# A change to a kernel

A Trainium2 kernel in Tile. Each change is traced through the code before it is run; then its result is given, and at the end why.

## The inputs

From the reference program:

~~~python
D_MODEL = 1024
BATCH = 1
SEQ = 256
DEPTH = 2
DEC_BATCH = 8
DEC_SEQ = 4
PAST_LEN = 2048
PAGE_SIZE = 128
HEAD_DIM = 64
A_WIDTH = D_MODEL // 2
N_HEADS = A_WIDTH // HEAD_DIM
DECAY_LORA = max(32, int(round(1.8 * D_MODEL ** 0.5 / 32)) * 32)
AAA_LORA = max(32, int(round(1.8 * D_MODEL ** 0.5 / 32)) * 32)
GATE_LORA = max(32, int(round(0.6 * D_MODEL ** 0.8 / 32)) * 32)
A_PROJ = 3 * A_WIDTH + DECAY_LORA + AAA_LORA + GATE_LORA
A_SPLITS = (A_WIDTH, 2 * A_WIDTH, 3 * A_WIDTH, 3 * A_WIDTH + DECAY_LORA, 3 * A_WIDTH + DECAY_LORA + AAA_LORA)
GN_EPS = 64e-5
POOL_WINDOWS = (2, 4, 8, 16)
N_POOL_GROUPS = len(POOL_WINDOWS)
B_WIDTH = D_MODEL // 2
POOL_GW = B_WIDTH // N_POOL_GROUPS
POOL_HIST = max(POOL_WINDOWS) - 1
P_TOTAL = A_PROJ + B_WIDTH
D_FF = 256 * ((8 * D_MODEL // 3 + 255) // 256)
N_SUB = 3
NORM_EPS = 1e-6
kernel_name = "rwkv7_pool_gated_hybrid_step"
_drawn_inputs = setup_inputs
def setup_inputs(seed: int = 0) -> dict:
    key = jax.random.key(seed)
    ks = iter(jax.random.split(key, 48))
    def nrm(shape, scale):
        return jax.random.normal(next(ks), shape, jnp.float32) * scale
    D = D_MODEL
    return {
        "x_prompt": nrm((BATCH, SEQ, D), 1.0),
        "x_sample": nrm((DEC_BATCH, DEC_SEQ, D), 1.0),
        "state_wkv": nrm((DEPTH, DEC_BATCH, N_HEADS, HEAD_DIM, HEAD_DIM), 0.3),
        "state_shift": nrm((DEPTH, DEC_BATCH, 1, A_PROJ), 1.0),
        "state_pool": nrm((DEPTH, DEC_BATCH, POOL_HIST, B_WIDTH), 1.0),
        "c_prompt": nrm((BATCH, D), 1.0),
        "c_sample": nrm((DEC_BATCH, D), 1.0),
        "norm_g": 1.0 + nrm((DEPTH, N_SUB, D), 0.05),
        "w_mod": nrm((DEPTH, D, 3 * N_SUB * D), 0.5 * D ** -0.5),
        "b_mod": nrm((DEPTH, 3 * N_SUB * D), 0.02),
        "w_ffn_in": nrm((DEPTH, 2, D, 2 * D_FF), D ** -0.5),
        "w_ffn_out": nrm((DEPTH, 2, D_FF, D), D_FF ** -0.5),
        "w_in": nrm((DEPTH, D, P_TOTAL), D ** -0.5),
        "mu_shift": jax.random.uniform(next(ks), (DEPTH, A_PROJ), jnp.float32),
        "w0": -1.0 + nrm((DEPTH, A_WIDTH), 1.0),
        "w2": nrm((DEPTH, DECAY_LORA, A_WIDTH), DECAY_LORA ** -0.5),
        "a0": nrm((DEPTH, A_WIDTH), 0.5),
        "a2": nrm((DEPTH, AAA_LORA, A_WIDTH), AAA_LORA ** -0.5),
        "g2": nrm((DEPTH, GATE_LORA, A_WIDTH), GATE_LORA ** -0.5),
        "k_k": 0.85 + nrm((DEPTH, A_WIDTH), 0.05),
        "k_a": 1.0 + nrm((DEPTH, A_WIDTH), 0.05),
        "r_k": nrm((DEPTH, N_HEADS, HEAD_DIM), 0.1),
        "ln_x_w": 1.0 + nrm((DEPTH, A_WIDTH), 0.05),
        "ln_x_b": nrm((DEPTH, A_WIDTH), 0.02),
        "w_pool": nrm((DEPTH, N_POOL_GROUPS, POOL_GW, POOL_GW), POOL_GW ** -0.5),
        "pool_scale": 1.0 + nrm((DEPTH, B_WIDTH), 0.1),
        "w_br_a": nrm((DEPTH, A_WIDTH, D), A_WIDTH ** -0.5),
        "w_br_b": nrm((DEPTH, B_WIDTH, D), B_WIDTH ** -0.5),
        "w_gate": nrm((DEPTH, D, 2 * D), D ** -0.5),
        "b_gate": nrm((DEPTH, 2 * D), 0.02),
        "w_out": nrm((DEPTH, D, D), D ** -0.5),
        "final_g": 1.0 + nrm((D,), 0.05),
    }
def setup_inputs(seed=0):
    import zlib
    import numpy as np
    out = dict(_drawn_inputs(seed))
    spreads = {}
    factors = {'ln_x_w': 8.0, 'ln_x_b': 21.539, 'b_gate': 8.0, 'pool_scale': 2.992}
    for name, (base, spread) in spreads.items():
        noise = np.random.default_rng([zlib.crc32(name.encode()), seed]).standard_normal(out[name].shape)
        drawn = base * np.exp(spread * noise) if base else spread * noise
        out[name] = __import__('jax').numpy.asarray(drawn.astype(out[name].dtype))
    for name, factor in factors.items():
        out[name] = (out[name] * factor).astype(out[name].dtype)
    return out
~~~

## The kernel

This version passes the check below. Parts that the changes do not touch are left out, as marked.

~~~python
import math
from contextlib import ExitStack
import numpy as np
import concourse.bass as bass
import concourse.tile as tile
from concourse import mybir
F32 = mybir.dt.float32
F32R = mybir.dt.float32r
AF = mybir.ActivationFunctionType
ALU = mybir.AluOpType
AX = mybir.AxisListType
PSUM = bass.MemoryType.PSUM
P = 128
D = 1024
KD = 8
TP = 256
NB = 8
TS = 4
NS = NB * TS
NT = TP + NS
DEPTH = 2
H = 8
HP = 4
CH = 64
NCH = TP // CH
DFF = 2816
KF = DFF // P
A_PROJ = 1824
NPA = 15
HIST = 15
WINDOWS = (2, 4, 8, 16)
PEXT = HIST + TP + NB * (HIST + TS)
SEXT = 1 + TP + NB * (TS + 1)
NC9 = 1 + NB
GN_EPS = 64e-5
NORM_EPS = 1e-6
C_DECAY = math.exp(-0.5)
IN_TILES = (
    [("la", 12)] + [("k", 4 + i) for i in range(4)] + [("r", i) for i in range(4)]
    + [("v", 8 + i) for i in range(4)] + [("gl", 13), ("gl", 14)]
    + [("pool", 15 + i) for i in range(4)]
)
SLOT = 16
STRIP = 8
def ffn_order(l, f):
    o = [("fi", l, f, m, k) for k in range(KD) for m in (0, KF, 1, KF + 1)]
    for j in range(2, KF):
        for m in (j, KF + j):
            o += [("fi", l, f, m, k) for k in range(KD)]
    o += [("fo", l, f, m, k) for m in range(KD) for k in range(KF)]
    return o
def mixer_order(l):
    o = [("in", l, 0, m, k) for k in range(KD) for m in range(4)]
    o += [("in", l, 0, m, k) for m in range(4, len(IN_TILES)) for k in range(KD)]
    for m in range(KD):
        o += [("ga", l, 0, KD + m, k) for k in range(KD)]
        o += [("bb", l, 0, m, k) for k in range(4)]
    o += [("ga", l, 0, m, k) for m in range(KD) for k in range(KD)]
    o += [("ba", l, 0, m, k) for m in range(KD) for k in range(4)]
    for h in range(2):
        o += [("wo", l, 0, m, k) for k in range(KD) for m in range(4 * h, 4 * h + 4)]
    return o
def weight_order():
    o = []
    for l in range(DEPTH):
        o += ffn_order(l, 0) + mixer_order(l) + ffn_order(l, 1)
    return o
PARAMS = [("norm_g", 24), ("b_mod", 72), ("mu", 15), ("w0", 4), ("a0", 4), ("k_k", 4), ("k_a", 4),
# ... lines 69 to 73 left out
NPAR = _o
CONSTS = [("ident", 128), ("bones", 128), ("cm", 128), ("ones", 128), ("hsel", 32), ("hb", 512),
# ... lines 76 to 81 left out
NCST = _o
def make_consts():
    c = np.zeros((P, NCST), np.float32)
    def put(name, a):
        o, w = COFF[name]
        c[: a.shape[0], o:o + w] = a.reshape(a.shape[0], w)
    p = np.arange(P)
    put("ident", np.eye(P, dtype=np.float32))
    same = (p[:, None] // 64 == p[None, :] // 64).astype(np.float32)
    put("bones", same)
    put("cm", np.eye(P, dtype=np.float32) - same / 64.0)
# ... lines 93 to 101 left out
    s, t = p % 64, np.arange(64)
    put("maskp", np.stack([s[:, None] < t, s[:, None] <= t], 1).astype(np.float32))
    s, t = p % 32, np.arange(32)
    blk = s[:, None] // TS == t // TS
    put("masks", np.stack([blk & (s[:, None] < t), blk & (s[:, None] <= t)], 1).astype(np.float32))
    put("bmask", ((p % 32)[:, None] // TS == np.arange(NB)).astype(np.float32))
    put("id32", ((p % 32)[:, None] == np.arange(32)).astype(np.float32))
    put("sel", ((p % 32)[:, None] == np.arange(NC9)).astype(np.float32))
    sc = np.ones(NT, np.float32)
    sc[0:TP:CH] = 0.0
# ... lines 112 to 115 left out
    put("eps", np.full((P, 1), NORM_EPS, np.float32))
    put("gneps", np.full((P, 1), GN_EPS, np.float32))
    return c
class Kernel:
    def __init__(self, ctx, tc, io):
        self.ctx, self.tc, self.nc, self.io = ctx, tc, tc.nc, io
        self.order = weight_order()
        self.wpos = 0
        self.nstrips = len(self.order) // STRIP
        self.raw, self.hl = {}, {}
        self.next_slot, self.next_split = 0, 0
        self.psn = 0
        self.fill = []
    def pool(self, name, bufs=1, **kw):
        return self.ctx.enter_context(self.tc.tile_pool(name=name, bufs=bufs, **kw))
    def load_slot(self):
        s = self.next_slot
        if s * SLOT >= len(self.order):
            return
        t = self.p_raw.tile([P, SLOT * P], F32, tag="raw", name=f"raw{s}")
        self.nc.sync.dma_start(out=t, in_=self.io["wflat"][s])
        self.raw[s] = t
        self.next_slot += 1
    def split_strip(self):
        j = self.next_split
        if j >= self.nstrips:
            return
        s, o = divmod(j * STRIP, SLOT)
        while self.next_slot <= s:
            self.load_slot()
        src = self.raw[s][:, o * P:(o + STRIP) * P]
        wh = self.p_hl.tile([P, STRIP * P], F32R, tag="wh", name=f"wh{j}")
        wl = self.p_hl.tile([P, STRIP * P], F32R, tag="wl", name=f"wl{j}")
        self.nc.scalar.copy(wh, src)
        self.nc.vector.tensor_tensor(out=wl, in0=src, in1=wh.bitcast(F32), op=ALU.subtract)
        self.hl[j] = (wh, wl)
        self.next_split += 1
        if o + STRIP == SLOT:
            del self.raw[s]
            self.load_slot()
    def weight(self, key):
        assert self.order[self.wpos] == key, (self.order[self.wpos], key)
        j, o = divmod(self.wpos, STRIP)
        while self.next_split <= min(j + self.AHEAD, self.nstrips - 1):
            self.split_strip()
        for x in [x for x in self.hl if x < j]:
            del self.hl[x]
        self.wpos += 1
        wh, wl = self.hl[j]
        return wh[:, o * P:(o + 1) * P], wl[:, o * P:(o + 1) * P]
    def mm3(self, ps, key, xh, xl, start, stop):
        wh, wl = self.weight(key)
        mm = self.nc.tensor.matmul
        mm(ps, wh, xh, start=start, stop=False)
        mm(ps, wh, xl, start=False, stop=False)
        mm(ps, wl, xh, start=False, stop=stop)
    def ps_mm(self):
        return self.p_mm.tile([P, 512], F32, tag="mm", name="psmm")
    def ps_wk(self):
        return self.p_wk.tile([P, 512], F32, tag="wk", name="pswk")
    def ps_any(self):
        self.psn += 1
        return self.ps_mm() if self.psn % 2 else self.ps_wk()
    def cst(self, name, rows=P):
        o, w = COFF[name]
        return self.consts[:rows, o:o + w]
    def par(self, l, name, i=None):
        o, w = POFF[name]
        if i is None:
            return self.params[l][:, o:o + w]
        return self.params[l][:, o + i:o + i + 1]
    def run_fill(self, n=1):
        for _ in range(n):
            while self.fill:
                try:
                    next(self.fill[0])
                    break
                except StopIteration:
                    self.fill.pop(0)
            else:
                return
    def drain_fill(self):
        while self.fill:
            self.run_fill()
    def load_mod(self, l, nb):
        t = []
        for h in range(2):
            m = self.p_raw.tile([P, 4, 512], F32, tag="raw", name=f"modw{l}_{nb}_{h}")
            self.nc.sync.dma_start(out=m, in_=self.io["wmod"][l, nb, h])
            t.append(m)
        return t
    def mod_rows(self, l, nb):
        nc = self.nc
        w = self.load_mod(l, nb)
        ps = self.ps_mm()
        for k in range(KD):
            q = k % 4
            nc.tensor.matmul(ps[32 * q:32 * q + 32, :], self.csilu[:, k, :], w[k // 4][:, k % 4, :],
                             start=(k < 4), stop=(k >= 4))
        rows = self.p_rows.tile([P, 512], F32, tag="rows", name="rows")
        nc.vector.tensor_copy(rows, ps)
        return rows
    def mod_cols(self, l, nb, rows):
        nc = self.nc
        ps = self.ps_mm()
        for j in range(4):
            nc.tensor.matmul(ps[:, 9 * j:9 * j + 9], rows[:, 128 * j:128 * j + 128], self.cst("sel"),
                             start=True, stop=True)
        o = POFF["b_mod"][0] + 4 * nb
        nc.vector.tensor_tensor(
            out=self.mod[l][:, 4 * nb:4 * nb + 4, :], in0=ps[:, 0:36].rearrange("p (j c) -> p j c", j=4),
            in1=self.params[l][:, o:o + 4].unsqueeze(2).to_broadcast([P, 4, NC9]), op=ALU.add)
        if nb % 2 == 0:
            return
        slot = nb // 2
        m = self.mod[l][:, 8 * slot:8 * slot + 8, :]
        if slot in (1, 4, 7):
            g = self.par(l, "norm_g")[:, 8 * (slot // 3):8 * (slot // 3) + 8]
            nc.vector.scalar_tensor_tensor(
                out=m, in0=m, scalar=1.0, in1=g.unsqueeze(2).to_broadcast([P, 8, NC9]),
                op0=ALU.add, op1=ALU.mult)
        elif slot in (2, 8):
            nc.vector.tensor_scalar(m, m, 0.5, None, op0=ALU.mult)
    def mod_stream(self, l, blocks):
        prev = None
        for nb in blocks:
            rows = self.mod_rows(l, nb)
            yield
            if prev is not None:
                self.mod_cols(l, *prev)
                yield
            prev = (nb, rows)
        self.mod_cols(l, *prev)
        yield
    def square(self, k):
        nc = self.nc
        x = self.x[:, k, :]
        if k == 0:
            self.ss = self.p_nrm.tile([P, NT], F32, tag="ss", name="ss")
            nc.gpsimd.tensor_tensor(out=self.ss, in0=x, in1=x, op=ALU.mult)
        elif k < KD - 1:
            t = self.p_nrm.tile([P, NT], F32, tag="sq", name="sq")
            nc.gpsimd.tensor_tensor(out=t, in0=x, in1=x, op=ALU.mult)
            nc.gpsimd.tensor_tensor(out=self.ss, in0=self.ss, in1=t, op=ALU.add)
        else:
            self.sq7 = self.p_nrm.tile([P, NT], F32, tag="sq7", name="sq7")
            nc.scalar.activation(out=self.sq7, in_=x, func=AF.Square)
    def rstd(self):
        nc = self.nc
        ps = self.ps_any()
        nc.tensor.matmul(ps[:, :NT], self.cst("ones"), self.ss, start=True, stop=False)
        nc.tensor.matmul(ps[:, :NT], self.cst("ones"), self.sq7, start=False, stop=True)
        r = self.p_nrm.tile([P, NT], F32, tag="rstd", name="rstd")
        nc.scalar.activation(out=r, in_=ps[:, :NT], func=AF.Sqrt, scale=1.0 / D, bias=self.cst("eps"))
        nc.vector.reciprocal(out=r, in_=r)
        return r
    def bc(self, m):
        return m[:, 1:NC9].unsqueeze(2).to_broadcast([P, NB, TS])
    def smp(self, ap):
        return ap.rearrange("p (b t) -> p b t", b=NB)
    def modnorm(self, l, sub):
        nc = self.nc
        r = self.rstd()
        uh = self.p_u.tile([P, KD, NT], F32R, tag="uh", name="uh")
        ul = self.p_u.tile([P, KD, NT], F32R, tag="ul", name="ul")
        for k in range(KD):
            sh = self.mod[l][:, 8 * (3 * sub) + k, :]
            g1 = self.mod[l][:, 8 * (3 * sub + 1) + k, :]
            t = self.p_nrm.tile([P, NT], F32, tag="xn", name="xn", bufs=2)
# ... lines 285 to 293 left out
    def split(self, src, hi, lo):
        self.nc.scalar.copy(hi, src)
        self.nc.vector.tensor_tensor(out=lo, in0=src, in1=hi.bitcast(F32), op=ALU.subtract)
    def residual(self, l, slot, m, ps):
        nc = self.nc
        x = self.x[:, m, :]
        g = self.mod[l][:, 8 * slot + m, :]
        nc.vector.scalar_tensor_tensor(out=x[:, :TP], in0=ps[:, :TP], scalar=g[:, 0:1], in1=x[:, :TP],
                                       op0=ALU.mult, op1=ALU.add)
        t = self.p_nrm.tile([P, NS], F32, tag="rs", name="rs", bufs=2)
        nc.vector.tensor_tensor(out=self.smp(t), in0=self.smp(ps[:, TP:NT]), in1=self.bc(g), op=ALU.mult)
        nc.vector.tensor_tensor(out=x[:, TP:], in0=x[:, TP:], in1=t, op=ALU.add)
        self.square(m)
    def ffn(self, l, f, nfill):
        nc = self.nc
        uh, ul = self.modnorm(l, 0 if f == 0 else 2)
        with self.tc.tile_pool(name=f"ffn{l}{f}", bufs=1) as ph:
            hh = ph.tile([P, KF, NT], F32R, tag="hh", name="hh")
            hl = ph.tile([P, KF, NT], F32R, tag="hlo", name="hl")
            def gated(j, pg, pu):
                s = ph.tile([P, NT], F32, tag="sg", name="sg", bufs=2)
                nc.scalar.activation(out=s, in_=pg[:, :NT], func=AF.Silu)
                h = ph.tile([P, NT], F32, tag="h", name="h", bufs=2)
                nc.vector.tensor_tensor(out=h, in0=s, in1=pu[:, :NT], op=ALU.mult)
                self.split(h, hh[:, j, :], hl[:, j, :])
            first = [self.ps_any() for _ in range(4)]
            for k in range(KD):
                for i, m in enumerate((0, KF, 1, KF + 1)):
                    self.mm3(first[i][:, :NT], ("fi", l, f, m, k), uh[:, k, :], ul[:, k, :], k == 0, k == KD - 1)
            gated(0, first[0], first[1])
# ... lines 324 to 332 left out
            for m in range(KD):
                ps = self.ps_any()
                for k in range(KF):
                    self.mm3(ps[:, :NT], ("fo", l, f, m, k), hh[:, k, :], hl[:, k, :], k == 0, k == KF - 1)
                self.residual(l, 2 if f == 0 else 8, m, ps)
            self.run_fill(nfill)
    def mixer(self, l):
        nc = self.nc
        tc = self.tc
        V, S, G, T = nc.vector, nc.scalar, nc.gpsimd, nc.tensor
        uh, ul = self.modnorm(l, 1)
        es = ExitStack()
        pl = es.enter_context(tc.tile_pool(name=f"mx{l}", bufs=1))
        def f4(name):
            return pl.tile([P, HP, NT], F32, tag=name, name=name)
        AR = pl.tile([P, HP, NCH, 2, CH], F32, tag="AR", name="AR")
        ARs = pl.tile([P, HP, 2, NS], F32, tag="ARs", name="ARs")
        BKs = pl.tile([P, HP, 2, NS], F32, tag="BKs", name="BKs")
        xk, xv, aa, bv, ex = f4("xk"), f4("xv"), f4("aa"), f4("bv"), f4("ex")
        sgl = pl.tile([P, 2, NT], F32, tag="sgl", name="sgl")
        gam = pl.tile([P, HP, NCH + NB], F32, tag="gam", name="gam")
        t2 = pl.tile([P, KD, NT], F32, tag="t2", name="t2")
        gA = pl.tile([P, KD, NT], F32, tag="gA", name="gA")
        shs = pl.tile([P, NPA, NB], F32, tag="shs", name="shs")
        sho = pl.tile([P, NPA, NC9], F32, tag="sho", name="sho")
        mu1 = pl.tile([P, NPA], F32, tag="mu1", name="mu1")
        ka1 = pl.tile([P, HP], F32, tag="ka1", name="ka1")
        nc.scalar.dma_start(out=shs, in_=self.io["shift"][l])
        V.tensor_scalar(mu1, self.par(l, "mu"), -1.0, 1.0, op0=ALU.mult, op1=ALU.add)
        V.tensor_scalar(ka1, self.par(l, "k_a"), -1.0, 1.0, op0=ALU.mult, op1=ALU.add)
        pe_cm = tc.tile_pool(name=f"mxe{l}", bufs=1)
        pe = pe_cm.__enter__()
        def e4(name):
            return pe.tile([P, HP, NT], F32, tag=name, name=name)
        xr, sig, cs, ep, en = e4("xr"), e4("sig"), e4("cs"), e4("ep"), e4("en")
        lora = pe.tile([P, 512], F32, tag="lora", name="lora")
        wpl = pe.tile([P, 4, P], F32, tag="wpl", name="wpl")
        nc.scalar.dma_start(out=lora, in_=self.io["lora"][l])
        nc.scalar.dma_start(out=wpl, in_=self.io["wpool"][l])
        xla = pe.tile([P, NT], F32, tag="xla", name="xla")
        th = pe.tile([64, NT], F32, tag="th", name="th")
        poolo = pe.tile([P, 4, NC9, HIST], F32, tag="poolo", name="poolo")
        def shifted(i, ps, dst):
            ext = pe.tile([P, SEXT], F32, tag="ext", name="ext", bufs=3)
# ... lines 377 to 389 left out
        def pooled(g, ps):
            w = WINDOWS[g]
            px = pe.tile([P, PEXT], F32, tag="px", name="px", bufs=2)
            pxs = px[:, HIST + TP:].rearrange("p (b t) -> p b t", b=NB)
            G.memset(px[:, 0:HIST], 0.0)
            nc.scalar.dma_start(out=poolo[:, g, 1:, :], in_=self.io["poolh"][l][:, g])
            G.tensor_copy(pxs[:, :, 0:HIST], poolo[:, g, 1:, :])
            S.copy(px[:, HIST:HIST + TP], ps[:, :TP])
            S.copy(pxs[:, :, HIST:], self.smp(ps[:, TP:NT]))
            cur, d = px, 1
            while d < w:
                nx = pe.tile([P, PEXT], F32, tag="pw", name="pw", bufs=2)
# ... lines 402 to 404 left out
            dd = pe.tile([P, NT], F32, tag="dd", name="dd", bufs=2)
# ... lines 406 to 416 left out
        def pool_out(g, dd):
            ps = self.ps_mm()
            T.matmul(ps[:, :NT], wpl[:, g, :], dd, start=True, stop=True)
            yb = pe.tile([P, NT], F32, tag="yb", name="yb", bufs=2)
            S.activation(out=yb, in_=ps[:, :NT], func=AF.Copy, scale=self.par(l, "pool_scale", g))
            self.split(yb, ybh[:, g, :], ybl[:, g, :])
        def lora_mm(which):
            for j in range(4):
                ps = self.ps_wk()
                rows = slice(0, 64) if which == "w" else slice(64, 128)
                rhs = th if which == "w" else xla[64:128, :]
                T.matmul(ps[:, :NT], lora[rows, 128 * j:128 * j + 128], rhs, start=True, stop=True)
                dst, b = (sig, "w0") if which == "w" else (aa, "a0")
                S.activation(out=dst[:, j, :], in_=ps[:, :NT], func=AF.Sigmoid, bias=self.par(l, b, j))
        dds = {}
        def project(m, ps):
            name, i = IN_TILES[m]
            if name == "la":
                shifted(i, ps, xla)
                S.activation(out=th, in_=xla[0:64, :], func=AF.Tanh)
            elif name in "krv":
                shifted(i, ps, {"k": xk, "r": xr, "v": xv}[name][:, i % 4, :])
            elif name == "gl":
                shifted(i, ps, sgl[:, i - 13, :])
                S.activation(out=sgl[:, i - 13, :], in_=sgl[:, i - 13, :], func=AF.Sigmoid)
            else:
                dds[i - 15] = pooled(i - 15, ps)
        def strip_in(m):
            ps = self.ps_mm()
            for k in range(KD):
                self.mm3(ps[:, :NT], ("in", l, 0, m, k), uh[:, k, :], ul[:, k, :], k == 0, k == KD - 1)
            project(m, ps)
        def st_decay():
            for j in range(HP):
                V.tensor_tensor_scan(out=cs[:, j, :], data0=self.cst("scan"), data1=sig[:, j, :], initial=0.0,
                                     op0=ALU.mult, op1=ALU.add)
            S.activation(out=en, in_=cs, func=AF.Exp, scale=C_DECAY)
            S.activation(out=ep, in_=cs, func=AF.Exp, scale=-C_DECAY)
            V.tensor_tensor(out=ex, in0=cs, in1=sig, op=ALU.subtract)
            S.activation(out=ex, in_=ex, func=AF.Exp, scale=-C_DECAY)
            V.tensor_copy(gam[:, :, 0:NCH], ep[:, :, CH - 1:TP:CH])
            V.tensor_copy(gam[:, :, NCH:], ep[:, :, TP + TS - 1:NT:TS])
        kk = cs
        def st_kk():
# ... lines 461 to 467 left out
            rn = pe.tile([8, NT], F32, tag="rn", name="rn")
# ... lines 469 to 475 left out
        def st_k():
            for j in range(HP):
                S.activation(out=sig[:, j, :], in_=aa[:, j, :], func=AF.Identity,
                             scale=self.par(l, "k_a", j), bias=ka1[:, j:j + 1])
            V.tensor_tensor(out=xk, in0=xk, in1=sig, op=ALU.mult)
        def st_ab():
            V.tensor_tensor(out=aa, in0=aa, in1=kk, op=ALU.mult)
            V.scalar_tensor_tensor(out=ex, in0=kk, scalar=-1.0, in1=ex, op0=ALU.mult, op1=ALU.mult)
            for j in range(HP):
                G.tensor_copy(AR[:, j, :, 0, :], ex[:, j, :TP].rearrange("p (c t) -> p c t", c=NCH))
            G.tensor_copy(ARs[:, :, 0, :], ex[:, :, TP:])
            V.tensor_tensor(out=aa, in0=aa, in1=en, op=ALU.mult)
        def st_bonus():
            for j in range(HP):
                V.scalar_tensor_tensor(out=sig[:, j, :], in0=xr[:, j, :], scalar=self.par(l, "r_k", j),
                                       in1=xk[:, j, :], op0=ALU.mult, op1=ALU.mult)
                ps = self.ps_wk()
                T.matmul(ps[:, :NT], self.cst("bones"), sig[:, j, :], start=True, stop=True)
                V.tensor_tensor(out=bv[:, j, :], in0=xv[:, j, :], in1=ps[:, :NT], op=ALU.mult)
        def st_rk():
            V.tensor_tensor(out=xk, in0=xk, in1=en, op=ALU.mult)
            for j in range(HP):
                V.tensor_tensor(out=AR[:, j, :, 1, :], in0=xr[:, j, :TP].rearrange("p (c t) -> p c t", c=NCH),
                                in1=ep[:, j, :TP].rearrange("p (c t) -> p c t", c=NCH), op=ALU.mult)
            V.tensor_tensor(out=ARs[:, :, 1, :], in0=xr[:, :, TP:], in1=ep[:, :, TP:], op=ALU.mult)
            G.tensor_copy(BKs[:, :, 0, :], aa[:, :, TP:])
            G.tensor_copy(BKs[:, :, 1, :], xk[:, :, TP:])
# ... lines 503 to 526 left out
        ybh = pe.tile([P, 4, NT], F32R, tag="en", name="ybh")
        ybl = pe.tile([P, 4, NT], F32R, tag="ep", name="ybl")
# ... lines 529 to 532 left out
        def gate_b():
            for m in range(KD):
# ... lines 535 to 539 left out
                gb = pe.tile([P, NT], F32, tag="gb", name="gb", bufs=2)
# ... lines 541 to 550 left out
        def gate_a():
            for m in range(KD):
                ps = self.ps_mm()
                for k in range(KD):
                    self.mm3(ps[:, :NT], ("ga", l, 0, m, k), uh[:, k, :], ul[:, k, :], k == 0, k == KD - 1)
                    if k == 3:
                        yield
                S.activation(out=gA[:, m, :], in_=ps[:, :NT], func=AF.Sigmoid, bias=self.par(l, "b_gate", m))
                yield
        for _ in gate_b():
# ... lines 561 to 564 left out
        pw_cm = tc.tile_pool(name=f"mxw{l}", bufs=1)
        pw = pw_cm.__enter__()
        tm = {n: pw.tile([P, 2, 512], F32, tag=f"tm{n}", name=f"tm{n}") for n in "ABKV"}
        MB = pw.tile([P, 2, 2, HP, 2, CH], F32, tag="MB", name="MB")
        MK = pw.tile([P, 2, 2, HP, 2, CH], F32, tag="MK", name="MK")
        UV = pw.tile([P, HP, 64], F32, tag="UV", name="UV")
        BKT = pw.tile([P, HP, 64], F32, tag="BKT", name="BKT")
        BKhs = pw.tile([P, HP, 2, NS], F32, tag="BKhs", name="BKhs")
        SCs = pw.tile([P, HP, 2, NS], F32, tag="SCs", name="SCs")
        AS = pw.tile([P, HP, 64], F32, tag="AS", name="AS")
        Xs = pw.tile([P, HP, 64], F32, tag="Xs", name="Xs")
        Gs = pw.tile([P, HP, NS], F32, tag="Gs", name="Gs")
        Mc = pw.tile([P, 16, 32], F32, tag="Mc", name="Mc")
        Gc = pw.tile([P, 16, 32], F32, tag="Gc", name="Gc")
        Tc = pw.tile([P, 16, 32], F32, tag="Tc", name="Tc")
# ... lines 580 to 594 left out
        ps = self.ps_wk()
# ... lines 596 to 609 left out
        def substitute():
            for s in range(31):
                n = 31 - s
                sh = pw.tile([P, 16, 32], F32, tag="sh", name="sh", bufs=2)
                V.stream_shuffle(sh[:, :, :n], Mc[:, :, s + 1:], [s] * 32)
                V.tensor_tensor(out=sh[:, :, :n], in0=sh[:, :, :n],
                                in1=Gc[:, :, s:s + 1].to_broadcast([P, 16, n]), op=ALU.mult)
                V.tensor_tensor(out=Gc[:, :, s + 1:], in0=Gc[:, :, s + 1:], in1=sh[:, :, :n], op=ALU.add)
                yield
        def substitute_s():
            g5 = Gs.rearrange("p h (b t) -> p h b t", b=NB)
            for s in range(TS - 1):
                sh = pw.tile([P, 16, 32], F32, tag="sh", name="sh", bufs=2)[:, :HP, :]
                V.stream_shuffle(sh, SCs[:, :, 0, :], [TS * (p // TS) + s for p in range(32)])
                s5 = sh.rearrange("p h (b t) -> p h b t", b=NB)
                n = TS - 1 - s
                V.tensor_tensor(out=s5[:, :, :, s + 1:], in0=s5[:, :, :, s + 1:],
                                in1=g5[:, :, :, s:s + 1].to_broadcast([P, HP, NB, n]), op=ALU.mult)
                V.tensor_tensor(out=g5[:, :, :, s + 1:], in0=g5[:, :, :, s + 1:], in1=s5[:, :, :, s + 1:], op=ALU.add)
        sub = substitute()
        def steps(n):
            for _ in range(n):
                next(sub, None)
# ... lines 633 to 658 left out
        AT, BT, KT, VT = (tm[n] for n in "ABKV")
        ps = self.ps_wk()
# ... lines 661 to 666 left out
        ps = self.ps_wk()
# ... lines 668 to 678 left out
        for hp in range(HP):
            s0 = pw.tile([P, NB, 64], F32, tag="s0", name="s0", bufs=2)
# ... lines 681 to 686 left out
            ms = pw.tile([P, NB, 64], F32, tag="ms", name="ms", bufs=2)
# ... lines 688 to 691 left out
        ps = self.ps_wk()
# ... lines 693 to 701 left out
        self.run_fill()
        ps = self.ps_wk()
        for hp in range(HP):
            for e in range(2):
# ... lines 706 to 712 left out
        Ysb = pl.tile([P, HP, NT], F32, tag="xk", name="Y")
        ps = self.ps_wk()
        for hp in range(HP):
            for e in range(2):
                r = slice(64 * e, 64 * e + 64)
                T.matmul(ps[r, 32 * hp:32 * hp + 32], UV[r, hp, :], SCs[r, hp, 1, :], start=True, stop=False)
                r2 = slice(64 * e + 32, 64 * e + 64)
                T.matmul(ps[r, 32 * hp:32 * hp + 32], AS[r2, hp, :], self.cst("ident")[r2, r2], start=False, stop=True)
        S.copy(Ysb[:, :, TP:], ps[:, 0:128].rearrange("p (h t) -> p h t", h=HP))
        for hp in range(HP):
            s0 = pw.tile([P, NB, 64], F32, tag="s0", name="s0", bufs=2)
            nc.scalar.dma_start(out=s0, in_=self.io["wkv"][l][:, hp])
            uv = pw.tile([P, NB, 64], F32, tag="ms", name="ms", bufs=2)
            G.tensor_tensor(out=uv, in0=UV[:, hp, :].unsqueeze(1).to_broadcast([P, NB, 64]), in1=bm, op=ALU.mult)
            G.tensor_tensor(out=s0, in0=s0, in1=gam[:, hp, NCH:].unsqueeze(2).to_broadcast([P, NB, 64]), op=ALU.mult)
            ps = self.ps_wk()
            for e in range(2):
                r = slice(64 * e, 64 * e + 64)
                T.matmul(ps[r, :], BKT[r, hp, :], uv[r].rearrange("p b v -> p (b v)"), start=True, stop=True)
            V.tensor_tensor(out=s0, in0=s0, in1=ps.rearrange("p (b v) -> p b v", b=NB), op=ALU.add)
            nc.sync.dma_start(out=self.io["o_wkvs"][l][:, hp], in_=s0)
            steps(2)
            self.run_fill()
        for i in range(2):
            ps = self.ps_wk()
            for h in range(H):
                hp, e = divmod(h, 2)
# ... lines 740 to 750 left out
        O1 = pw.tile([P, 16, 32], F32, tag="sh", name="O1", bufs=2)
        ps = self.ps_wk()
        for i in range(2):
            for e in range(2):
# ... lines 755 to 765 left out
        for q in range(2):
            r, r2 = slice(64 * q, 64 * q + 32), slice(64 * q + 32, 64 * q + 64)
            G.tensor_copy(G64[r, :, :, :, 0, 0:32].rearrange("p i e h t -> p (i e h) t"), Gc[r])
            G.tensor_copy(G64[r2, :, :, :, 0, 32:64].rearrange("p i e h t -> p (i e h) t"), Gc[r2])
        ps = self.ps_wk()
        for u in range(16):
            for q in range(2):
# ... lines 773 to 779 left out
        WT = pl.tile([P, 2, HP, 2, CH], F32, tag="aa", name="WT")
        for q in range(2):
            ps = self.ps_wk()
            r = slice(64 * q, 64 * q + 64)
            for hp in range(HP):
# ... lines 785 to 790 left out
        UT = pl.tile([P, 2, 512], F32, tag="ex", name="UT")
        Sbd = {c: pw.tile([P, HP, 128], F32, tag=("Mc", "Tc", "Gc")[c - 1], name=f"S{c}") for c in range(1, NCH)}
        Sfin = pw.tile([P, HP, 64], F32, tag="Sf", name="Sf")
        for c in range(1, NCH):
            G.memset(Sbd[c], 0.0)
        for c in range(NCH):
            i, q = divmod(c, 2)
            r = slice(64 * q, 64 * q + 64)
            if q == 0:
                ups = self.ps_wk()
                for h in range(H):
                    hp, e = divmod(h, 2)
                    for qq in range(2):
                        rr = slice(64 * qq, 64 * qq + 64)
                        T.matmul(ups[rr, 64 * h:64 * h + 64], G64[rr, i, e, hp, 0, :], X1[rr, i, e, hp, 0, :],
                                 start=(h == 0), stop=(c + qq == 0 and h == H - 1))
            pps = self.ps_wk()
            for h in range(H):
                hp, e = divmod(h, 2)
                T.matmul(pps[64 * e:64 * e + 64, 64 * hp:64 * hp + 64], KT[r, i, 64 * h:64 * h + 64],
                         VT[r, i, 64 * h:64 * h + 64], start=(hp == 0), stop=False)
            if c:
                for hp in range(HP):
                    T.matmul(ups[r, 128 * hp:128 * hp + 128], WT[:, q, hp, i, :], Sbd[c][:, hp, :],
                             start=False, stop=(hp == HP - 1))
                sg = pw.tile([P, HP, 64], F32, tag="Sg", name="Sg")
                for e in range(2):
# ... lines 818 to 823 left out
            for h in range(H):
                hp, e = divmod(h, 2)
                T.matmul(pps[64 * e:64 * e + 64, 64 * hp:64 * hp + 64], BT[r, i, 64 * h:64 * h + 64],
                         UT[r, i, 64 * h:64 * h + 64], start=False, stop=(hp == HP - 1))
            p3 = pps[:, 0:256].rearrange("p (h v) -> p h v", h=HP)
            for e in range(2):
                re = slice(64 * e, 64 * e + 64)
                dst = Sbd[c + 1][re, :, 64 * e:64 * e + 64] if c + 1 < NCH else Sfin[re]
                if c:
                    V.tensor_tensor(out=dst, in0=sg[re], in1=p3[re], op=ALU.add)
                else:
                    V.tensor_copy(dst, p3[re])
            self.run_fill()
        nc.sync.dma_start(out=self.io["o_wkvp"][l], in_=Sfin)
        Yv = Ysb[:, :, :TP].rearrange("p h (i q t) -> p h i q t", i=2, q=2)
        for q in range(2):
            ps = self.ps_wk()
            r = slice(64 * q, 64 * q + 64)
            n = 0
            for i in range(2):
                c = 2 * i + q
                for hp in range(HP):
                    o = 128 * hp + 64 * i
                    for e in range(2):
                        h = 2 * hp + e
                        d = ps[64 * e:64 * e + 64, o:o + 64]
                        T.matmul(d, VT[r, i, 64 * h:64 * h + 64], MK[r, i, e, hp, 1, :],
                                 start=(n == 0), stop=False)
                        T.matmul(d, UT[r, i, 64 * h:64 * h + 64], MB[r, i, e, hp, 1, :],
                                 start=False, stop=(i == 1 and hp == HP - 1 and c == 0))
                    n += 1
            for i in range(2):
                c = 2 * i + q
                if c:
                    for hp in range(HP):
                        o = 128 * hp + 64 * i
                        T.matmul(ps[:, o:o + 64], Sbd[c][:, hp, :], AR[:, hp, c, 1, :],
                                 start=False, stop=(i == 1 and hp == HP - 1))
            S.copy(Yv[:, :, :, q, :], ps.rearrange("p (h i t) -> p h i t", h=HP, i=2))
            self.run_fill()
        pw_cm.__exit__(None, None, None)
        pt_cm = tc.tile_pool(name=f"mxt{l}", bufs=1)
        pt = pt_cm.__enter__()
        g2a = pt.tile([P, 512], F32, tag="g2a", name="g2a")
        g2b = pt.tile([32, 512], F32, tag="g2b", name="g2b")
        nc.scalar.dma_start(out=g2a, in_=self.io["g2a"][l])
        nc.scalar.dma_start(out=g2b, in_=self.io["g2b"][l])
        yw = pt.tile([P, HP, NT], F32, tag="yw", name="yw")
        sq = pt.tile([P, HP, NT], F32, tag="ysq", name="ysq")
        for j in range(HP):
            ps = self.ps_wk()
            T.matmul(ps[:, :NT], self.cst("cm"), Ysb[:, j, :], start=True, stop=True)
            S.activation(out=sq[:, j, :], in_=ps[:, :NT], func=AF.Square)
            V.tensor_scalar(yw[:, j, :], ps[:, :NT], self.par(l, "ln_w", j), None, op0=ALU.mult)
        self.run_fill()
        ps = self.ps_wk()
        for j in range(HP):
            T.matmul(ps[:8, :NT], self.cst("hsel")[:, 8 * j:8 * j + 8], sq[:, j, :], start=(j == 0), stop=(j == HP - 1))
        rn = pt.tile([8, NT], F32, tag="yrn", name="yrn")
# ... lines 883 to 887 left out
        yah = pt.tile([P, HP, NT], F32R, tag="yah", name="yah")
        yal = pt.tile([P, HP, NT], F32R, tag="yal", name="yal")
        for j in range(HP):
            ps = self.ps_wk()
            T.matmul(ps[:, :NT], self.cst("hb", 8)[:, 128 * j:128 * j + 128], rn, start=True, stop=True)
            pg = self.ps_wk()
            T.matmul(pg[:, :NT], g2a[:, 128 * j:128 * j + 128], sgl[:, 0, :], start=True, stop=False)
            T.matmul(pg[:, :NT], g2b[:, 128 * j:128 * j + 128], sgl[0:32, 1, :], start=False, stop=True)
            V.tensor_tensor(out=yw[:, j, :], in0=yw[:, j, :], in1=ps[:, :NT], op=ALU.mult)
            V.scalar_tensor_tensor(out=yw[:, j, :], in0=yw[:, j, :], scalar=self.par(l, "ln_b", j), in1=bv[:, j, :],
                                   op0=ALU.add, op1=ALU.add)
            V.tensor_tensor(out=yw[:, j, :], in0=yw[:, j, :], in1=pg[:, :NT], op=ALU.mult)
            self.split(yw[:, j, :], yah[:, j, :], yal[:, j, :])
        mh = self.p_u.tile([P, KD, NT], F32R, tag="uh", name="mh")
        ml = self.p_u.tile([P, KD, NT], F32R, tag="ul", name="ml")
        for m in range(KD):
            ps = self.ps_mm()
            for k in range(4):
                self.mm3(ps[:, :NT], ("ba", l, 0, m, k), yah[:, k, :], yal[:, k, :], k == 0, k == 3)
            V.tensor_tensor(out=gA[:, m, :], in0=gA[:, m, :], in1=ps[:, :NT], op=ALU.mult)
            V.tensor_tensor(out=gA[:, m, :], in0=gA[:, m, :], in1=t2[:, m, :], op=ALU.add)
            self.split(gA[:, m, :], mh[:, m, :], ml[:, m, :])
        for hf in range(2):
            pss = [self.ps_mm() if hf == 0 else self.ps_wk() for _ in range(4)]
            for k in range(KD):
                for i in range(4):
                    self.mm3(pss[i][:, :NT], ("wo", l, 0, 4 * hf + i, k), mh[:, k, :], ml[:, k, :], k == 0, k == KD - 1)
            for i in range(4):
                self.residual(l, 5, 4 * hf + i, pss[i])
        pt_cm.__exit__(None, None, None)
        es.close()
    def run(self):
        nc, io = self.nc, self.io
        self.AHEAD = 1
        p_c = self.pool("const")
        self.p_raw = self.pool("raw", bufs=3)
        self.p_hl = self.pool("hl", bufs=2)
        self.p_rows = self.pool("rows", bufs=2)
        self.p_nrm = self.pool("nrm", bufs=1)
        self.p_u = self.pool("u", bufs=1)
        self.p_mm = self.pool("psmm", bufs=4, space=PSUM)
        self.p_wk = self.pool("pswk", bufs=4, space=PSUM)
        self.consts = p_c.tile([P, NCST], F32, name="consts")
        nc.scalar.dma_start(out=self.consts, in_=io["consts"])
        cc = p_c.tile([P, KD, NC9], F32, name="cc")
        nc.scalar.dma_start(out=cc, in_=io["c"])
        self.x = p_c.tile([P, KD, NT], F32, name="x")
        nc.scalar.dma_start(out=self.x, in_=io["x"])
        self.params, self.mod = [], []
        for l in range(DEPTH):
            t = p_c.tile([P, NPAR], F32, name=f"par{l}")
            nc.scalar.dma_start(out=t, in_=io["params"][l])
            self.params.append(t)
            self.mod.append(p_c.tile([P, 72, NC9], F32, name=f"mod{l}"))
        fg = p_c.tile([P, KD], F32, name="fg")
        nc.scalar.dma_start(out=fg, in_=io["final_g"])
        self.csilu = p_c.tile([P, KD, 32], F32, name="csilu")
        nc.vector.memset(self.csilu, 0.0)
        nc.scalar.activation(out=self.csilu[:, :, :NC9], in_=cc, func=AF.Silu)
        for k in range(KD):
            self.square(k)
        for _ in self.mod_stream(0, range(0, 4)):
            pass
        for _ in self.mod_stream(0, range(4, 18)):
            pass
        for l in range(DEPTH):
            if l + 1 < DEPTH:
                self.fill = [self.mod_stream(l + 1, range(0, 18))]
            self.ffn(l, 0, 6)
            self.mixer(l)
            self.drain_fill()
            self.ffn(l, 1, 6)
        r = self.rstd()
        yo = self.p_u.tile([P, KD, NT], F32, tag="uh", name="yo")
        for k in range(KD):
            nc.vector.tensor_tensor(out=yo[:, k, :], in0=self.x[:, k, :], in1=r, op=ALU.mult)
            nc.vector.tensor_scalar(yo[:, k, :], yo[:, k, :], fg[:, k:k + 1], None, op0=ALU.mult)
            if k % 4 == 3:
                nc.sync.dma_start(out=io["o_y"][:, k - 3:k + 1], in_=yo[:, k - 3:k + 1, :])
        assert self.wpos == len(self.order)
def colmajor(a, n):
    b = np.zeros(n * P, np.float32)
    b[: a.size] = a.ravel()
    return b.reshape(n, P).T
def pack(inp):
    d = {k: np.asarray(v) for k, v in inp.items()}
    f = np.float32
    o = {}
    x = np.concatenate([d["x_prompt"].reshape(TP, D), d["x_sample"].reshape(NS, D)], 0)
    o["x"] = x.T.reshape(KD, P, NT).transpose(1, 0, 2)
    c = np.concatenate([d["c_prompt"], d["c_sample"]], 0)
    o["c"] = c.T.reshape(KD, P, NC9).transpose(1, 0, 2)
    o["consts"] = make_consts()
    win = np.zeros((DEPTH, D, 19 * P), f)
    win[:, :, :A_PROJ] = d["w_in"][:, :, :A_PROJ]
    win[:, :, NPA * P:] = d["w_in"][:, :, A_PROJ:]
    src = {"fi": lambda l, f_: d["w_ffn_in"][l, f_], "fo": lambda l, f_: d["w_ffn_out"][l, f_],
           "in": lambda l, f_: win[l], "ga": lambda l, f_: d["w_gate"][l],
           "ba": lambda l, f_: d["w_br_a"][l], "bb": lambda l, f_: d["w_br_b"][l],
           "wo": lambda l, f_: d["w_out"][l]}
    order = weight_order()
    wf = np.empty((len(order) // SLOT, P, SLOT, P), f)
    for n, (name, l, f_, m, k) in enumerate(order):
        if name == "in":
            m = IN_TILES[m][1]
        wf[n // SLOT, :, n % SLOT] = src[name](l, f_)[k * P:(k + 1) * P, m * P:(m + 1) * P]
    o["wflat"] = wf.reshape(len(order) // SLOT, P, SLOT * P)
    wm = d["w_mod"].reshape(DEPTH, 2, 4, P, 18, 512)
    o["wmod"] = wm.transpose(0, 4, 1, 3, 2, 5)
    par = np.zeros((DEPTH, P, NPAR), f)
    names = {"norm_g": "norm_g", "b_mod": "b_mod", "mu": "mu_shift", "w0": "w0", "a0": "a0", "k_k": "k_k", "k_a": "k_a",
             "r_k": "r_k", "ln_w": "ln_x_w", "ln_b": "ln_x_b", "pool_scale": "pool_scale", "b_gate": "b_gate"}
    for l in range(DEPTH):
        for n, (off, w) in POFF.items():
            par[l, :, off:off + w] = colmajor(d[names[n]][l], w)
    o["params"] = par
    o["final_g"] = colmajor(d["final_g"], KD)
    o["lora"] = np.concatenate([d["w2"], d["a2"]], 1)
    o["g2a"] = d["g2"][:, :P]
    o["g2b"] = d["g2"][:, P:]
    o["wpool"] = d["w_pool"].transpose(0, 2, 1, 3)
    sh = np.zeros((DEPTH, NB, NPA * P), f)
    sh[:, :, :A_PROJ] = d["state_shift"][:, :, 0]
    o["shift"] = sh.reshape(DEPTH, NB, NPA, P).transpose(0, 3, 2, 1)
    ph = d["state_pool"].reshape(DEPTH, NB, HIST, 4, P)
    o["poolh"] = ph.transpose(0, 4, 3, 1, 2)
    st = d["state_wkv"].reshape(DEPTH, NB, HP, 2, 64, 64)
    o["wkv"] = st.transpose(0, 3, 5, 2, 1, 4).reshape(DEPTH, P, HP, NB, 64)
    return {k: np.ascontiguousarray(v) for k, v in o.items()}
OUTS = {"o_y": (P, KD, NT), "o_wkvp": (DEPTH, P, HP, 64), "o_wkvs": (DEPTH, P, HP, NB, 64),
        "o_shift": (DEPTH, P, NPA, NC9), "o_pool": (DEPTH, P, 4, NC9, HIST)}
def unpack(r):
    y = r["o_y"].transpose(1, 0, 2).reshape(D, NT).T
    yp = np.ascontiguousarray(y[:TP]).reshape(1, TP, D)
    ys = np.ascontiguousarray(y[TP:]).reshape(NB, TS, D)
    wp = r["o_wkvp"].reshape(DEPTH, 2, 64, HP, 64).transpose(0, 3, 1, 4, 2).reshape(DEPTH, 1, H, 64, 64)
    ws = r["o_wkvs"].reshape(DEPTH, 2, 64, HP, NB, 64).transpose(0, 4, 3, 1, 5, 2).reshape(DEPTH, NB, H, 64, 64)
    sh = r["o_shift"].transpose(0, 3, 2, 1).reshape(DEPTH, NC9, NPA * P)[:, :, :A_PROJ]
    po = r["o_pool"].transpose(0, 3, 4, 2, 1).reshape(DEPTH, NC9, HIST, 4 * P)
    return (yp, ys, np.ascontiguousarray(wp), np.ascontiguousarray(sh[:, 0:1])[:, :, None, :],
            np.ascontiguousarray(po[:, 0:1]), np.ascontiguousarray(ws),
            np.ascontiguousarray(sh[:, 1:])[:, :, None, :], np.ascontiguousarray(po[:, 1:]))
def kernel(**inputs):
    import concourse.bacc as bacc
    from concourse.bass_utils import run_bass_kernel_spmd
    arrays = pack(inputs)
    nc = bacc.Bacc("TRN2", target_bir_lowering=False, num_devices=1)
    io = {}
    for name, a in arrays.items():
        io[name] = nc.dram_tensor(f"in_{name}", a.shape, F32, kind="ExternalInput").ap()
    for name, shape in OUTS.items():
        io[name] = nc.dram_tensor(name, shape, F32, kind="ExternalOutput").ap()
    with tile.TileContext(nc) as tc, ExitStack() as ctx:
        with tc.manual_schedule():
            Kernel(ctx, tc, io).run()
    r = run_bass_kernel_spmd(nc, [{f"in_{k}": v for k, v in arrays.items()}], core_ids=[0])
    return unpack(r.results[0])
~~~

## The check

Each version is built for the chip and then run in the instruction-level simulator with its race detector on. The run must end, and the outputs must be finite and agree with the reference within bounds. A version can fail by a data race, a semaphore race, a deadlock, NaN or inf, wrong values, a read of memory that it has not written, or a refusal by the build. The simulator fills memory that was never written with NaN and refuses most reads of bytes that still belong to an earlier tile. Tile gives a tile its slot at its first write; tiles of one tag take their slots in the order in which the code first writes them, while other ready work may be reordered; a deadlock over slots is found when the kernel is built.

## Change 1, to the kernel above

~~~diff
--- before.py
+++ after.py
@@ -40,8 +40,8 @@
     + [("v", 8 + i) for i in range(4)] + [("gl", 13), ("gl", 14)]
     + [("pool", 15 + i) for i in range(4)]
 )
-SLOT = 16
-STRIP = 8
+SLOT = 8
+STRIP = 4
 def ffn_order(l, f):
     o = [("fi", l, f, m, k) for k in range(KD) for m in (0, KF, 1, KF + 1)]
     for j in range(2, KF):
@@ -125,6 +125,7 @@
         self.raw, self.hl = {}, {}
         self.next_slot, self.next_split = 0, 0
         self.psn = 0
+        self.last = None
         self.fill = []
     def pool(self, name, bufs=1, **kw):
         return self.ctx.enter_context(self.tc.tile_pool(name=name, bufs=bufs, **kw))
@@ -165,10 +166,12 @@
         return wh[:, o * P:(o + 1) * P], wl[:, o * P:(o + 1) * P]
     def mm3(self, ps, key, xh, xl, start, stop):
         wh, wl = self.weight(key)
-        mm = self.nc.tensor.matmul
-        mm(ps, wh, xh, start=start, stop=False)
-        mm(ps, wh, xl, start=False, stop=False)
-        mm(ps, wl, xh, start=False, stop=stop)
+        for n, (w, x) in enumerate(((wh, xh), (wh, xl), (wl, xh))):
+            if self.last is None:
+                self.last = self.nc.tensor.matmul(ps, w, x, start=start, stop=False)
+                continue
+            with self.tc.issue_after(self.last.ins):
+                self.last = self.nc.tensor.matmul(ps, w, x, start=start and n == 0, stop=stop and n == 2)
     def ps_mm(self):
         return self.p_mm.tile([P, 512], F32, tag="mm", name="psmm")
     def ps_wk(self):
@@ -199,25 +202,25 @@
             self.run_fill()
     def load_mod(self, l, nb):
         t = []
-        for h in range(2):
-            m = self.p_raw.tile([P, 4, 512], F32, tag="raw", name=f"modw{l}_{nb}_{h}")
-            self.nc.sync.dma_start(out=m, in_=self.io["wmod"][l, nb, h])
+        for h in range(4):
+            m = self.p_mw.tile([P, 2, 512], F32, tag="modw", name=f"modw{l}_{nb}_{h}")
+            self.nc.sync.dma_start(out=m, in_=self.io["wmod"][l, nb, :, 2 * h:2 * h + 2])
             t.append(m)
         return t
     def mod_rows(self, l, nb):
         nc = self.nc
         w = self.load_mod(l, nb)
-        ps = self.ps_mm()
+        ps = self.p_md.tile([P, 512], F32, tag="md", name="psmd")
         for k in range(KD):
             q = k % 4
-            nc.tensor.matmul(ps[32 * q:32 * q + 32, :], self.csilu[:, k, :], w[k // 4][:, k % 4, :],
+            nc.tensor.matmul(ps[32 * q:32 * q + 32, :], self.csilu[:, k, :], w[k // 2][:, k % 2, :],
                              start=(k < 4), stop=(k >= 4))
         rows = self.p_rows.tile([P, 512], F32, tag="rows", name="rows")
         nc.vector.tensor_copy(rows, ps)
         return rows
     def mod_cols(self, l, nb, rows):
         nc = self.nc
-        ps = self.ps_mm()
+        ps = self.p_md.tile([P, 512], F32, tag="md", name="psmd")
         for j in range(4):
             nc.tensor.matmul(ps[:, 9 * j:9 * j + 9], rows[:, 128 * j:128 * j + 128], self.cst("sel"),
                              start=True, stop=True)
@@ -908,7 +911,7 @@
             V.tensor_tensor(out=gA[:, m, :], in0=gA[:, m, :], in1=t2[:, m, :], op=ALU.add)
             self.split(gA[:, m, :], mh[:, m, :], ml[:, m, :])
         for hf in range(2):
-            pss = [self.ps_mm() if hf == 0 else self.ps_wk() for _ in range(4)]
+            pss = [self.ps_mm() if hf == 0 or i == 0 else self.ps_wk() for i in range(4)]
             for k in range(KD):
                 for i in range(4):
                     self.mm3(pss[i][:, :NT], ("wo", l, 0, 4 * hf + i, k), mh[:, k, :], ml[:, k, :], k == 0, k == KD - 1)
@@ -918,15 +921,17 @@
         es.close()
     def run(self):
         nc, io = self.nc, self.io
-        self.AHEAD = 1
+        self.AHEAD = 0
         p_c = self.pool("const")
-        self.p_raw = self.pool("raw", bufs=3)
-        self.p_hl = self.pool("hl", bufs=2)
-        self.p_rows = self.pool("rows", bufs=2)
+        self.p_raw = self.pool("raw", bufs=4)
+        self.p_mw = self.pool("modw", bufs=2)
+        self.p_hl = self.pool("hl", bufs=4)
+        self.p_rows = self.pool("rows", bufs=1)
         self.p_nrm = self.pool("nrm", bufs=1)
         self.p_u = self.pool("u", bufs=1)
         self.p_mm = self.pool("psmm", bufs=4, space=PSUM)
-        self.p_wk = self.pool("pswk", bufs=4, space=PSUM)
+        self.p_wk = self.pool("pswk", bufs=3, space=PSUM)
+        self.p_md = self.pool("psmd", bufs=1, space=PSUM)
         self.consts = p_c.tile([P, NCST], F32, name="consts")
         nc.scalar.dma_start(out=self.consts, in_=io["consts"])
         cc = p_c.tile([P, KD, NC9], F32, name="cc")
@@ -992,8 +997,8 @@
             m = IN_TILES[m][1]
         wf[n // SLOT, :, n % SLOT] = src[name](l, f_)[k * P:(k + 1) * P, m * P:(m + 1) * P]
     o["wflat"] = wf.reshape(len(order) // SLOT, P, SLOT * P)
-    wm = d["w_mod"].reshape(DEPTH, 2, 4, P, 18, 512)
-    o["wmod"] = wm.transpose(0, 4, 1, 3, 2, 5)
+    wm = d["w_mod"].reshape(DEPTH, KD, P, 18, 512)
+    o["wmod"] = wm.transpose(0, 3, 2, 1, 4)
     par = np.zeros((DEPTH, P, NPAR), f)
     names = {"norm_g": "norm_g", "b_mod": "b_mod", "mu": "mu_shift", "w0": "w0", "a0": "a0", "k_k": "k_k", "k_a": "k_a",
              "r_k": "r_k", "ln_w": "ln_x_w", "ln_b": "ln_x_b", "pool_scale": "pool_scale", "b_gate": "b_gate"}
@@ -1038,7 +1043,6 @@
     for name, shape in OUTS.items():
         io[name] = nc.dram_tensor(name, shape, F32, kind="ExternalOutput").ap()
     with tile.TileContext(nc) as tc, ExitStack() as ctx:
-        with tc.manual_schedule():
-            Kernel(ctx, tc, io).run()
+        Kernel(ctx, tc, io).run()
     r = run_bass_kernel_spmd(nc, [{f"in_{k}": v for k, v in arrays.items()}], core_ids=[0])
     return unpack(r.results[0])
~~~

### Trace

1. The hunks in order.
 - `SLOT` 16→8, `STRIP` 8→4: raw tiles go from 8 KiB to 4 KiB a partition, and wh/wl from 4 KiB to 2 KiB.
 - `self.last` is added. `mm3` chains each matmul behind the previous one with `issue_after`.
 - `load_mod`: four `[P, 2, 512]` tiles of a new tag `modw`, instead of two of `raw`.
 - `mod_rows` and `mod_cols`: PSUM now comes from a new tag `md`, not `mm`.
 - `wo`: the second half takes one `mm` and three `wk` banks, not four `wk`.
 - Pools: AHEAD 1→0, raw 3→4, modw 2, hl 2→4, rows 2→1, wk 4→3, md 1.
 - `pack`: `wmod` gets a new layout.
 - `manual_schedule` is removed, so the scheduler may reorder.

2. Weight slots. One ffn has 4·8 + 20·2·8 + 8·22 = 32+320+176 = 528 keys. The mixer has 152+96+64+32+64 = 408. Two layers give 2·(1056+408) = 2928. 2928/8 = 366 slots and 2928/4 = 732 strips, both whole. In `split_strip`, j=0 gives s=0, o=0; j=1 gives s=0, o=4, and o+4 == 8 deletes raw[0] and loads the next. The last, j=731, gives s=365, o=4, and `load_slot` returns because 366·8 ≥ 2928. `pack` uses the same SLOT, so host and kernel agree.

3. Does AHEAD=0 leave a strip missing? `while self.next_split <= min(j + 0, 731)` splits strip j at its first key, so `self.hl[j]` exists. That closes it.

4. `wmod` indices. `reshape(DEPTH, KD, P, 18, 512)` followed by axes (0,3,2,1,4) gives (2,18,128,8,512). `io["wmod"][l, nb, :, 2h:2h+2]` is [128,2,512], matching the tile. `w[k // 2][:, k % 2, :]` picks k=0 from tile 0 row 0 and k=7 from tile 3 row 1. The D index is k·128+p, as for `csilu`. The values are unchanged.

5. Space. raw+modw is 4·4+2·4 = 24 KiB against 3·8 = 24 before. hl is 2·4·2 = 16 KiB against 2·2·4 = 16. rows falls by 2 KiB. PSUM is 4+3+1 = 8 banks, and the Trainium skill's PSUM page gives 8 banks a partition, so it fits exactly.

6. `mm3` flags. On the first call `self.last is None` uses `start=start, stop=False` with n=0, as intended. Later ones use `start and n == 0` and `stop and n == 2`, the same flags as before. The chain orders TensorE instructions in trace order, so no edge points backwards.

7. Do two `modw` buffers suffice for four tiles? The DMA into tile 2 needs the slot of tile 0, which is released by matmuls k=0 and k=1. These need tile 0, `csilu` and the `md` tile, none of which needs tile 2. Matmuls 2 and 3 release tile 1 for tile 3. This works whenever the `md` slot is available.

8. First trip of `mod_stream(0, range(0, 4))`, before any ffn. Call the `mod_rows(nb)` PSUM tile A(nb), the `mod_cols(nb)` tile C(nb), and the SBUF tile R(nb). The generator runs `rows = self.mod_rows(l, nb)` and only then `self.mod_cols(l, *prev)`. Trace order is therefore A0, R0, then A1, R1, then C0, then A2, R2, C1, and so on. For nb=0, A0 takes the single `md` bank, `tensor_copy(rows, ps)` takes the single `rows` slot for R0, and A0 is released. R0 is not released: its readers are the four matmuls `rows[:, 128 * j:128 * j + 128]` in `mod_cols(0)`.

9. Trip nb=1. A1 is next of tag `md` and takes the bank freed by A0. A1 is released only after its sole reader, `nc.vector.tensor_copy(rows, ps)`, which writes R1. R1 needs the only `rows` slot (`self.p_rows = self.pool("rows", bufs=1)`), still R0's until `mod_cols(0)` has run its matmuls.

10. Can `mod_cols(0)` run to free R0? Its first matmul writes C0, of tag `md`, and `self.p_md` has `bufs=1`. The bank belongs to A1. So C0 waits for A1's release, A1's release waits for the copy into R1, R1 waits for R0's release, and R0 waits for the matmuls that write C0. The ring is closed.

11. Could the scheduler, now free to reorder, put C0 ahead of A1? Tiles of one tag are first written in the order of the code, and A1's matmuls come before C0's. C0 cannot overtake, even if its inputs are ready while A1's weights still load. With the old pools, rows=2 let R1 be written while R0 was live, and the PSUM tiles of `mod_rows` and `mod_cols` came from `mm`, with four banks; neither holds now. No skipped line intervenes, since `mod_rows`, `mod_cols`, `mod_stream` and `run` are printed.

12. Remaining places, briefly. The `wo` second half takes one `mm` tile, freed by the first residual of the first half, and three `wk` tiles, equal to the pool; by that count it does not block. In the chunk loop, `ups`, `pps` and the next `pps` make three. Parts of `gate_b` and `ffn` are left out and not judged. The later fill streams would meet the same ring, after the first.

13. Weighing. The layout, counts and flags hold. The ring between `rows` (one slot) and `md` (one bank) occurs at the second block of the first modulation stream, on every schedule that keeps the tag order, before any ffn work. It involves only slot waits, so no wrong value or unwritten read precedes it. The forecast is a deadlock over slots, expected while the kernel is built.

Verdict before the run: it deadlocks (chance of passing: 3 in 100).

### Result

The version deadlocked.

~~~text
DeadlockException: Deadlock detected!
Tile ext_3493 (needed by I-3494, InstMemset from kernel.py::381) is waiting for a slot of tag 'ext' (without tag= or offset=, a tile's tag is its name) of pool 'mxe0' (bufs=3); all of that tag's slots are held by ext_3462, ext_3473, ext_3483.
Tile px_4243 (needed by I-4244, InstMemset from kernel.py::397) is waiting for a slot of tag 'px' (without tag= or offset=, a tile's tag is its name) of pool 'mxe0' (bufs=2); all of that tag's slots are held by px_4135, px_4185.
Tile wh4_722 (needed by I-724, InstTensorCopy from kernel.py::150) is waiting for a slot of tag 'wh' of pool 'hl' (bufs=4); all of that tag's slots are held by wh0_654, wh1_670, wh2_688, wh3_704.
Tile xn_601 (needed by I-602, InstTensorTensor from kernel.py::288) is waiting for a slot of tag 'xn' (without tag= or offset=, a tile's tag is its name) of pool 'nrm' (bufs=2); all of that tag's slots are held by xn_587, xn_594.
Tile raw6_858 (needed by I-859, InstDMACopy from kernel.py::137) is waiting for a slot of tag 'raw' of pool 'raw' (bufs=4); all of that tag's slots are held by raw2_708, raw3_742, raw4_776, raw5_823.
Tile psmd_162 (needed by I-163, InstMatmult from kernel.py::225) is waiting for a slot of tag 'md' of pool 'psmd' (bufs=1); all of that tag's slots are held by psmd_151.
Tile rows_160 (needed by I-161, InstTensorCopy from kernel.py::219) is waiting for a slot of tag 'rows' (without tag= or offset=, a tile's tag is its name) of pool 'rows' (bufs=1); all of that tag's slots are held by rows_141.
Tile modw0_2_2_172 (needed by I-173, InstDMACopy from kernel.py::207) is waiting for a slot of tag 'modw' of pool 'modw' (bufs=2); all of that tag's slots are held by modw0_2_0_168, modw0_2_1_170.
If the tiles on a line above must be live at the same time, raise bufs= for their tag or give some of them another tag.
  line 1045, in kernel: with tile.TileContext(nc) as tc, ExitStack() as ctx:
~~~

## Trying a fix

Steps 8 to 10 found this fault. In the message psmd_162 waits for the `md` bank held by psmd_151, and rows_160 waits for the `rows` slot held by rows_141: the second accumulator, its copy and the first rows tile. A repair must give the second copy a slot while the first rows tile still lives.

~~~diff
--- before.py
+++ after.py
@@ -927,5 +927,5 @@
         self.p_mw = self.pool("modw", bufs=2)
         self.p_hl = self.pool("hl", bufs=4)
-        self.p_rows = self.pool("rows", bufs=1)
+        self.p_rows = self.pool("rows", bufs=2)
         self.p_nrm = self.pool("nrm", bufs=1)
         self.p_u = self.pool("u", bufs=1)
~~~

With two `rows` slots, R1 is copied while R0 lives; that frees the `md` bank for C0, whose matmuls free R0 before R2 is written. One bank then suffices for every block. The extra 2 KiB brings these SBUF pools back to the total before the change. The risks left are a ring in omitted lines that use the three `wk` banks, and matmul groups that the scheduler may now order differently; neither is indicated by the message. Chance of passing: 80 in 100.

The patched version passed the check.

The run confirms that `rows` with `bufs=2` clears the slot deadlock with one `md` bank; the patched version was not run on a chip. The patch cures the fault for the check, adds no order, and gives up the cut of `rows` from two slots to one. The cause's "must give the second copy a slot" is too narrow: a second `md` bank would also open this ring. All eight banks are in use, however, and the two `wo` halves hold four `mm` tiles and then one `mm` and three `wk` tiles at once, so a bank taken from either pool would make them block.

## Why change 1 failed

The rule that decides the case is the check's: tiles of one tag are first written in code order, so a waiting tile cannot be passed by a later one of its tag. The slot counts come from the code. Before the change, `rows` with `bufs=2` and `mm` with four banks protected the same `mod_stream` lines, and either spare slot would open the ring.

On a chip. The build stops while the instructions are being ordered, so no program exists and nothing reaches a chip.

The trace in hindsight. Steps 8 to 10 decided it, and step 11 closed the way out by the tag order. Step 13 goes too far in one phrase: "before any ffn work" is true of the code order only, since the message shows wh0 to wh3 and two xn tiles of the first ffn already holding slots. The ring itself does not depend on that phrase. Step 6 is too broad where it says that the chain orders TensorE instructions: `issue_after` links only the matmuls of `mm3`, and those of the modulation stream lie outside it.

Step 7's condition, "whenever the `md` slot is available", is what the modw0_2_2_172 line shows failing. Step 12 set `gate_b` and `ffn` aside as left out; the patched version keeps three `wk` banks and one `md` bank and passes, which settles that doubt and the `wo` count for the check. That later fill streams would meet the ring was not run.

To carry over. When a change cuts buffer counts under a generator that starts the next block before it finishes the previous one, list the first writes of each tag in code order. A ring closes when the next block's tile cannot be released without a slot that the previous block still holds, and the previous block cannot give that slot up without the slot of the next block's tile.
